# A change to a kernel

A Trainium2 kernel in raw Bass. Each change is traced through the code before it is run; then its result is given, and at the end why.

## The inputs

From the reference program:

~~~python
D_MODEL = 1024
BATCH = 1
SEQ = 512
DEPTH = 2
GRID_W = 64
CTX_LEN = 256
N_EVEN = (DEPTH + 1) // 2
N_ODD = DEPTH // 2
EPS = 1e-6
ROPE_THETA = 10000.0
CONV_K = 5
Q_BLOCK = 128
DN_HEADS = 8
DN_DK = 128
DN_DV = 128
DN_CHUNK = 64
SSD_HEADS = 16
SSD_HEAD_DIM = 64
SSD_GROUPS = 2
SSD_STATE = 128
SSD_CHUNK = 128
SSD_INNER = SSD_HEADS * SSD_HEAD_DIM
DA_HEADS = 8
DA_DIM = 64
MLA_HEADS = 8
MLA_Q_RANK = 512
MLA_KV_RANK = 256
MLA_NOPE = 128
MLA_ROPE = 64
MLA_V = 128
FFN_HIDDEN = ((8 * D_MODEL + 3 * 256 - 1) // (3 * 256)) * 256
DN_QK = DN_HEADS * DN_DK
DN_VW = DN_HEADS * DN_DV
SSD_BC = SSD_GROUPS * SSD_STATE
EV_CONV = 2 * DN_QK + DN_VW + SSD_INNER + 2 * SSD_BC
EV_GATE = DN_VW + SSD_INNER
EV_SMALL = 4 * DN_HEADS + 2 * SSD_HEADS
EV_IN = EV_CONV + EV_GATE + EV_SMALL
EV_CONV_SPLITS = [DN_QK, 2 * DN_QK, 2 * DN_QK + DN_VW, 2 * DN_QK + DN_VW + SSD_INNER, 2 * DN_QK + DN_VW + SSD_INNER + SSD_BC]
EV_MIX = DN_VW + SSD_INNER
DA_QK = DA_HEADS * 2 * DA_DIM
~~~

The reference program's inputs, by name, type and shape:

~~~text
x: float32 [1, 512, 1024]
c: float32 [1, 1024]
ctx: float32 [1, 256, 1024]
c_ctx: float32 [1024]
ada_w: float32 [2, 1024, 6144]
ada_b: float32 [2, 6144]
norm_mix: float32 [2, 1024]
norm_ffn: float32 [2, 1024]
ffn_w_in: float32 [2, 1024, 5632]
ffn_w_out: float32 [2, 2816, 1024]
ev_w_in: float32 [1, 1024, 6720]
ev_conv_w: float32 [1, 5, 4608]
ev_conv_b: float32 [1, 4608]
dn_a_log: float32 [1, 2, 8]
dn_dt_bias: float32 [1, 2, 8]
dn_norm: float32 [1, 128]
ssd_a_log: float32 [1, 2, 16]
ssd_dt_bias: float32 [1, 2, 16]
ssd_d: float32 [1, 16]
ssd_norm: float32 [1, 1024]
ev_w_out: float32 [1, 2048, 1024]
od_w_in: float32 [1, 1024, 3904]
da_q_norm: float32 [1, 64]
da_k_norm: float32 [1, 64]
da_lambda: float32 [1, 4, 64]
da_sub_norm: float32 [1, 128]
mla_q_a_norm: float32 [1, 512]
mla_w_uq: float32 [1, 512, 1536]
mla_kv_a_norm: float32 [1, 256]
mla_w_ukv: float32 [1, 256, 2048]
mla_q_norm: float32 [1, 192]
mla_k_norm: float32 [1, 192]
od_w_out: float32 [1, 2048, 1024]
~~~

## The kernel

This version passes the check below. Parts that the changes do not touch are left out, as marked.

~~~python
import math
from contextlib import ExitStack
import numpy as np
import concourse.bass as bass
from concourse import mybir
P = 128
D = 1024
KD = D // P
LAT = 512
CTX = 256
T = LAT + CTX
NT = T // P
# ... lines 13 to 120 left out
SQUARED = {r: [(k, (0, 1)) for k in range(WHOLE[r])] + [(k, (x,)) for x in range(2) for k in range(WHOLE[r], KD)] for r in (1, 2, 3)}
SQUARED0 = {r: sum(len(SQUARED[x]) for x in range(1, r)) for r in (1, 2, 3)}
ADDED = {r: [(k, parts) for k, parts in SQUARED[r] if 0 < k < KD - 1] for r in (1, 2, 3)}
# ... lines 124 to 130 stand in the diff
          "ss_su": ("rec_su", 20), "ss_ssum": ("dn_ss", 2), "sd_turn": ("dn_x6", 12), "sd_bc": ("dn_y5", 12), "sd_tok": ("dn_kv", 24),
          "sd_gf": ("dn_gg", 10), "sd_e": ("dn_e", 12), "sd_rhs": ("dn_rhs", 24), "sd_rha": ("dn_sq", 4),
          "ss_sq": ("dn_orec", 12), "ss_ln": ("dn_oln", 12), "ss_root": ("dn_og", 12), "sd_high": ("dn_y6", 12),
          "sd_low": ("dn_ot", 12), "sd_cb": ("dn_at", 36), "sd_gm": ("dn_ke", 12), "sd_m": ("rec_acc", 12),
          "sd_yi": ("rec_sd", 16), "ss_t": ("rec_t", 20), "ss_acc": ("rec_o", 24), "ss_s": ("rec_s", 20),
# ... lines 136 to 143 stand in the diff
    v = np.zeros((P, SMALL), np.float32)
    def put(col, src):
        src = np.asarray(src).reshape(-1, P)
        v[:, col:col + src.shape[0]] = src.T
# ... lines 148 to 161 left out
    for col, src in ((V_DAQ, a["da_q_norm"]), (V_DAK, a["da_k_norm"]),
                     (V_MQR, a["mla_q_norm"][:, P:P + 64]), (V_MKR, a["mla_k_norm"][:, P:P + 64])):
# ... lines 164 to 176 left out
    S = schedule()
# ... lines 178 to 211 left out
def ada_blocks(w):
# ... lines 213 to 217 left out
    rows = np.asarray(w).transpose(0, 2, 1).reshape(48, 2, P, D).transpose(0, 2, 1, 3)
# ... lines 219 to 221 left out
def build(nc, a, out, scr):
    f32, f32r = mybir.dt.float32, mybir.dt.float32r
    ALU, ACT, AX = mybir.AluOpType, mybir.ActivationFunctionType, mybir.AxisListType
    ds = bass.ds
    S = schedule()
    whole = ExitStack()
    table = {}
    def sig(name):
        name = SHARED[name][0] if name in SHARED else name
        if name not in table:
            table[name] = whole.enter_context(nc.semaphore(name))
        return table[name]
    def past(name):
        return SHARED[name][1] if name in SHARED else 0
    def tile(stack, name, shape, dt=f32):
        return stack.enter_context(nc.sbuf_tensor(name, [P] + shape, dt))
    with whole:
# ... lines 239 to 256 left out
        ps = whole.enter_context(nc.psum_tensor("ps", [P, 8, 512], f32))
# ... lines 258 to 271 left out
        with ExitStack() as st:
# ... lines 273 to 290 left out
            with ExitStack() as s2:
                Gh, Gl = tile(s2, "Gh", [8, T], f32r), tile(s2, "Gl", [8, T], f32r)
                sgb = [tile(s2, f"sgb{j}", [T]) for j in range(2)]
                hdb = [tile(s2, f"hdb{j}", [T]) for j in range(2)]
                adl = tile(s2, "adl", [2, D])
# ... lines 296 to 302 stand in the diff
        with ExitStack() as st:
            tile(st, "mixed", [96 * 256])
            with ExitStack() as s2:
                mst = [tile(s2, f"mst{j}", [T]) for j in range(4)]
# ... lines 307 to 356 left out
        def place(name, kb, shape, dt=f32):
            with ExitStack() as st:
                if kb:
                    tile(st, f"{name}_at", [256 * kb])
                return tile(st, name, shape, dt)
# ... lines 362 to 371 left out
        cbd = place("cbd", 14, [P + NT * 32])
        cbf, dte = cbd[:, 0:P], cbd[:, P:P + NT * 32].rearrange("p (t n) -> p t n", t=NT)
        grows, heads_of = place("grows", 32, [T], f32r), place("heads_of", 72, [32 * 64], f32r)
        MhL, MhC = place("MhL", 32, [16, LAT], f32r), place("MhC", 80, [16, CTX], f32r)
        MlL, MlC = place("MlL", 64, [8, LAT], f32r), place("MlC", 96, [8, CTX], f32r)
# ... lines 377 to 392 stand in the diff
            for e in ("pe", "act", "dve", "pool"):
                eng.wait_ge(sig(f"{e}_phase"), k)
        def phase_end(eng, name, n=1):
            eng.drain().then_inc(sig(f"{name}_phase"), n)
        def loop(eng, n, body, first=0):
# ... lines 398 to 401 left out
        class Link:
            def __init__(self, eng, name, start=0):
                self.eng, self.sem, self.n = eng, sig(name), start
            def __call__(self, ins):
                self.n = self.n + 1
                ins.then_inc(self.sem, 1)
                self.eng.wait_ge(self.sem, self.n)
        def wide(t, k=KD, w=256):
            return t[:, 0:k * w].rearrange("p (k n) -> p k n", k=k)
        def load_slab(sp, n, i):
            w = width(n, i)
            sp.wait_ge(sig("slab_lo"), 2 * i + n + 1)
            for x in range(2):
                h = slice(x * w // 2, (x + 1) * w // 2)
                src = a["slabs"][n + 2 * i, :, h] if type(i) is int else \
                    a["slabs"][ds(2 * i + n, 1), :, h].rearrange("a p n -> p (a n)")
                sp.dma_start(raw[n % 2][:, h], src).then_inc(sig(f"slab_in{n % 2}"), 16)
# ... lines 419 to 425 left out
        def hi_slab(act, n, i, before=None):
# ... lines 427 to 430 left out
            nc.scalar.activation(Wh[n % 2][:, 0:w], raw[n % 2][:, 0:w], ACT.Copy).then_inc(sig("slab_hi"), 1)
# ... lines 432 to 436 left out
        scr_p = scr["chunks"].rearrange("m p t -> p m t")
        vscr = scr["values"]
        mix_p = scr["mix"].rearrange("m p t -> p m t")
        def product(pe, pair, use, lhs, rhs, k, w, m=P, order=None, ready=None, cols=None, done="gemm_done", span=None):
            if use is not None:
                pe.wait_ge(sig(f"gemm_evac{pair}"), use + 1)
            for s, c in enumerate(order or range(k)):
# ... lines 444 to 447 left out
                for b, at, t0, t1 in cols or ((0, 0, 0, min(w, 512)), (1, 0, 512, w)):
# ... lines 449 to 453 left out
                    last = nc.tensor.matmul(o, lhs(c)[1], rhs(c, t0, t1)[0], start=False, stop=(s == k - 1))
# ... lines 455 to 459 left out
        def pe_wide(pe, name, k, hh, hl, w, ready=None, r=None):
# ... lines 461 to 539 left out
        def pe_fo_split(pe):
            n0, ns, u0, c0 = S["fo02"]
            first, n = sum(GROUPS[:2]), GROUPS[2]
            def chunk(k, j, **more):
# ... lines 544 to 550 left out
                at = (k % 2) * P
# ... lines 552 to 654 left out
            nc.tensor.matmul(ps[:, 5, 384:386], ones, lam[:, 6:8], start=True, stop=True).then_inc(sig("lam_sum"), 1)
# ... lines 656 to 833 left out
        def unit(slot, d, last=NT - 1, first=0):
# ... lines 835 to 841 left out
        def scol(j, c, d, g, h0=0, n=8):
            at = 16 + 16 * d + 8 * g + h0
            return gcol[:, j, c, at:at + n]
        def pe_ssd(pe):
# ... lines 846 to 874 left out
            def within(n):
# ... lines 876 to 880 left out
                for h in range(8):
                    half = slice(64 * (h % 2), 64 * (h % 2) + 64)
# ... lines 883 to 885 left out
            def read(slot, d):
# ... lines 887 to 893 left out
                if n:
                    name, count = read_free(slot, d)
# ... lines 896 to 899 left out
            def spread(slot, d):
# ... lines 901 to 910 left out
                for j in range(4):
                    at = 16 * g + 8 * d + 2 * j
# ... lines 913 to 970 left out
        UNITS = []
        for first, n, w, span, gain, r in ((0, 8, LAT, 64, V_DAQ, 0), (8, 8, T, 64, V_DAK, 1), (36, 1, T, 64, V_MKR, 3),
                                           (16, 8, LAT, P, V_MQN, None), (24, 4, LAT, 64, V_MQR, 2), (28, 8, T, P, V_MKN, None)):
            for m in range(n):
                UNITS.append((first + m, w, span, gain, r, sum(x[4] is not None for x in UNITS)))
        QKV = []
# ... lines 977 to 985 left out
        STORED = [x for x in QKV if x[3] != "latent"]
        ROOTS = [x for x in QKV if x[3] == "unit" or x[3] == "latent" and x[4] in (3, 5)]
        def chunk_width(x):
            return UNITS[x[4]][1] if x[3] == "unit" else T if x[3] == "rows" or x[4] >= 4 else LAT
        def latent(t, k):
            at = LAT * min(k, 4) + T * max(k - 4, 0)
# ... lines 992 to 1029 left out
        def pe_sums(pe, x):
# ... lines 1031 to 1036 left out
            first, last = (True, True) if kind == "unit" else (m in (0, 4), m in (3, 5))
# ... lines 1038 to 1045 left out
            ins.then_inc(sig("un_ss" if kind == "unit" else "la_ss"), 1)
        def pe_qkv1(pe):
            pe.wait_ge(sig("ada_taken"), ADA_ROWED + 64)
            for q, x in enumerate(QKV):
                name, n, cc = x[0:3]
                if name == "uq1" and x[4] == 17:
                    pe.wait_ge(sig("la_lo"), 6)
                    pe.wait_ge(sig("la_hi"), 6)
# ... lines 1054 to 1058 left out
        for hh in range(2):
# ... lines 1060 to 1065 left out
        def group_first(n):
            return 28 * (n // 12) + sum(len(groups_of(m)) for m in range(n % 12))
        def pe_attention(pe):
# ... lines 1069 to 1105 stand in the diff
                if j == 0:
                    pe.wait_ge(sig("at_p"), past("at_p") + 12 * i + n + 1)
                pe.wait_ge(sig("at_pt"), past("at_pt") + 28 * i + g + 1)
                for s_, (b, kt) in enumerate(groups_of(n)[j]):
                    ins = nc.tensor.transpose(ps[:, 6, s_ * P:(s_ + 1) * P], prb[n % 3][:, b, kt * P:(kt + 1) * P], ident)
                ins.then_inc(sig("at_tr"), 1)
            def output(i, n, j):
                g, groups = group_first(n) + j, groups_of(n)
                kind, hh, x = ITEMS[n % 12]
                if j == 0:
                    pe.wait_ge(sig("at_o"), past("at_o") + 12 * i + n + 1)
# ... lines 1117 to 1123 stand in the diff
                                           pT[g % 4][:, y * w // P:(y + 1) * w // P, :], start=(kt == 0), stop=(kt == NT - 1))
                if j == len(groups) - 1:
                    ins.then_inc(sig("at_pv"), 1)
            def turn(i, first, last):
# ... lines 1128 to 1143 left out
            pe.wait_ge(sig("un_sin"), 21)
# ... lines 1145 to 1212 left out
        def act_high(act, r, w, layer, part, k):
            act.wait_ge(sig("mod_done"), 8 * r + k + 1)
            c = 48 * layer + 8 * part + k
            x, dst = mdl[k % 4], mdl[k % 4] if k % 2 else Hh[:, k, :]
# ... lines 1217 to 1224 left out
        def act_square(act, r, j):
            k, parts = SQUARED[r][j]
            t0, t1 = HALVES[r][parts[0]][0], HALVES[r][parts[-1]][1]
            dst = nrs if k == 0 else nsl
            if 0 < k < KD - 1:
                y = ADDED0[r] + ADDED[r].index((k, parts))
                dst = nsq[y % 2]
# ... lines 1232 to 1240 left out
        def act_part_high(act, r, x, k):
            layer, part, _ = NORM_OF[r]
            hh, (t0, t1) = H1h if r == 3 else Hh, HALVES[r][x]
            act.wait_ge(sig("nq_md"), 16 * (r - 1) + 8 * x + k + 1)
            src, bias = nmd[k % 4][:, 0:t1 - t0], mod[:, int(t0 >= LAT), 48 * layer + 8 * part + k:48 * layer + 8 * part + k + 1]
# ... lines 1246 to 1591 left out
        def act_late(act, name, i, jj):
            if name not in LATE:
                return
            u, per, half, _ = late_chunk(name, i, jj)
# ... lines 1596 to 1601 left out
        def act_ffn(act, layer, w):
            for grp, n in enumerate(GROUPS):
                name = f"fi{layer}{grp}"
                def hidden(i, jj, u0):
# ... lines 1606 to 1613 left out
                    elif jj == 0:
                        act.wait_ge(sig("nq_ld"), 16)
                        act.dma_start(adl[:, :, :], a["cond"]).then_inc(sig("small_in"), 16)
                    else:
                        act.wait_ge(sig("small_in"), 64)
# ... lines 1619 to 1621 left out
                if (layer, grp) == (0, 2):
                    act_fo_split(act)
# ... lines 1624 to 1642 stand in the diff
                act.wait_ge(sig("at_tr"), 28 * i + group_first(n) + 8 - len(groups_of(n - 1)) - len(groups_of(n - 2)))
                st, b0 = stat[n % 3], 3 * (n % 2)
                for x in range(2):
                    ins = nc.scalar.activation(prb[n % 3][:, x, :], banks(b0, 3, 2 * T)[:, x * T:(x + 1) * T], ACT.Exp,
                                               bias=st[:, x:x + 1], scale=(64 if kind == "da" else 192) ** -0.5,
# ... lines 1648 to 1654 left out
            def taken(i, n):
                kind, hh, x = ITEMS[n % 12]
                act.wait_ge(sig("at_pv"), past("at_pv") + 12 * i + n + 4)
                w, c = (P, x * P) if kind == "da" else (2 * P, 2 * x * P)
                nc.scalar.activation(att[:, ds(2 * i + (hh if kind == "da" else 8 + hh), 1), c:c + w], ps[:, 7:8, 0:w], ACT.Copy)\
# ... lines 1660 to 1676 stand in the diff
                        copied(k, m, j)
                        if j == 0 and not (first and n == 1):
# ... lines 1679 to 1686 stand in the diff
                turn(i, False, False)
            turn(3, False, True)
# ... lines 1689 to 1693 left out
        def scalar_program(act):
# ... lines 1695 to 1697 left out
            act.wait_ge(sig("small_in"), 32)
            act.wait_ge(sig("ones_set"), 2)
# ... lines 1700 to 1702 left out
            nc.scalar.activation(gWh[:, :], graw[:, :], ACT.Copy).then_inc(sig("gate_hi"), 1)
# ... lines 1704 to 1707 left out
            nc.scalar.activation(grow[0:64, :], pairbank(1, T)[0:64, :], ACT.Copy).then_inc(sig("gate_rows"), 1)
            def gates():
                act.wait_ge(sig("gate_step"), 3)
                nc.scalar.activation(bet[:, :, :], gts[:, :, 0:16], ACT.Exp, scale=-1.0).then_inc(sig("gate_exp"), 1)
                nc.scalar.activation(spw[1][:, :, :], spw[1][:, :, :], ACT.Exp).then_inc(sig("gate_exp"), 1)
                nc.scalar.activation(alog[:, :], alog[:, :], ACT.Exp).then_inc(sig("gate_exp"), 1)
                nc.scalar.activation(lam[:, 2:4], lam[:, 0:2], ACT.Exp).then_inc(sig("gate_exp"), 1)
# ... lines 1715 to 1731 left out
            for s in range(10):
                if s < 8:
# ... lines 1734 to 1736 left out
                    nc.scalar.activation(Ah[:, 8 + s, :], att[:, 8 + s, :], ACT.Copy).then_inc(sig("an_hi"), 1)
# ... lines 1738 to 1745 left out
                if s >= 2:
                    act.wait_ge(sig("an_n"), past("an_n") + s - 1)
                    nc.scalar.activation(Ah[:, s - 2, :], att[:, s - 2, :], ACT.Copy).then_inc(sig("an_hi"), 1)
            act_out(act, "out1", 3)
# ... lines 1750 to 1756 stand in the diff
                w = chunk_width(x)
                act.wait_ge(sig("gemm_done"), chunk + 1)
                if kind == "latent":
                    nc.scalar.activation(latent(Lr, m), pairbank(cc, w), ACT.Copy).then_inc(sig("la_sq"), 1)
                else:
# ... lines 1762 to 1767 left out
                    ins.then_inc(sig("un_raw"), 1)
# ... lines 1769 to 1774 left out
            def rooted(x):
# ... lines 1776 to 1779 left out
                unit = kind == "unit"
                act.wait_ge(sig("un_ss" if unit else "la_ss"), m + 1)
                if y >= 2:
                    v = ROOTS[y - 2]
                    act.wait_ge(sig("un_done" if v[3] == "unit" else "la_n"), v[4] + 1)
                rs = urs[y % 2][:, 0:w]
                nc.scalar.activation(rs, banks(6, 2, w), ACT.Ln, scale=1.0 / (UNITS[m][2] if unit else 512 if m == 3 else 256),
# ... lines 1787 to 1792 stand in the diff
            for q, x in enumerate(QKV):
# ... lines 1794 to 1799 left out
                        act_part_high(act, 2, 1, k)
# ... lines 1801 to 1806 stand in the diff
                        latent_high(k)
# ... lines 1808 to 1816 stand in the diff
                for jj in range(2):
                    if not (last and jj == 1 and not prefetch):
# ... lines 1819 to 1831 left out
        def pool_deltanet(pool, g):
# ... lines 1833 to 1847 left out
            nc.gpsimd.tensor_copy(bpad[:, :, 0:24].rearrange("p d (c x) -> p d c x", c=NT),
                                  bet[:, :, :].rearrange("p c (d x) -> p d c x", d=2)[:, :, :, ds(4 * g, 4)]).then_inc(sig("dn_gg"), 1)
            nc.gpsimd.memset(bpad[:, :, 24:32], 0.0)
            nc.gpsimd.memset(KEc[:, :, 24:32], 0.0).then_inc(sig("dn_z"), 1)
# ... lines 1852 to 1854 left out
            nc.gpsimd.memset(Vall[:, :, :, :].rearrange("p d i n -> p (d i n)"), 0.0).then_inc(sig("dn_z"), 1)
# ... lines 1856 to 1896 left out
        def pool_ssd(pool):
# ... lines 1898 to 1905 left out
            def faded(slot, d):
# ... lines 1907 to 1910 left out
                pool.wait_ge(sig("ss_ch"), past("ss_ch") + READS.index((g, k, d)) + 1)
                h = hst[g][d][:, :].rearrange("p (h n) -> p h n", h=8)
                nc.gpsimd.tensor_tensor(h, h, scol(4, c, d, g).unsqueeze(2).broadcast_to([P, 8, 64]), ALU.mult).then_inc(sig("ss_sd"), 1)
            def scaled(slot, d):
# ... lines 1915 to 1918 left out
                pool.wait_ge(sig("sd_tok"), past("sd_tok") + 2 * SITEMS.index((g, c)) + 2)
                if k:
                    pool.wait_ge(sig("ss_su"), past("ss_su") + UPDATES.index((g, k - 1, d)) + 1)
                at = 16 * d + 8 * g
                nc.gpsimd.tensor_tensor(sxs[g][d][:, :].rearrange("p (h n) -> p h n", h=8),
                                        xtok[:, g, c, :].rearrange("p (h n) -> p h n", h=8),
                                        dte[:, c, at:at + 8].unsqueeze(2).broadcast_to([P, 8, 64]), ALU.mult).then_inc(sig("ss_x"), 1)
# ... lines 1926 to 1936 left out
            for i in range(-1, max(SFIN) + 1):
# ... lines 1938 to 1946 left out
                scaled(i + 1, 0)
# ... lines 1948 to 1971 stand in the diff
            nc.gpsimd.memset(csil[:, :, :], 0.0)
            nc.gpsimd.memset(epsc[:, 0:1], EPS)
            nc.gpsimd.memset(epsc[:, 1:2], P * EPS).then_inc(sig("ones_set"), 1)
            lo_slab(pool, 0, 0)
            pool.wait_ge(sig("gate_hi"), 1)
            nc.gpsimd.tensor_tensor(gWl[:, :], graw[:, :], gWh[:, :].bitcast(f32), ALU.subtract).then_inc(sig("gate_lo"), 1)
# ... lines 1978 to 1982 left out
            for j in range(2):
                for e in (0, 514, 772):
                    nc.gpsimd.memset(ubuf[j][:, e:e + 2], 0.0).then_inc(sig("edges"), 1)
# ... lines 1986 to 1998 left out
            for grp in range(3):
                pool_stage(pool, f"fi0{grp}")
# ... lines 2001 to 2010 stand in the diff
            for s, k in enumerate(ATT_ORDER):
                pool.wait_ge(sig("an_hi"), past("an_hi") + s + 1)
                nc.gpsimd.tensor_tensor(Al[:, k, :], att[:, k, :], Ah[:, k, :].bitcast(f32), ALU.subtract).then_inc(sig("an_lo"), 1)
# ... lines 2014 to 2034 left out
        def dve_gains(dve, r):
            layer, part, gain = NORM_OF[r]
# ... lines 2037 to 2040 left out
        def dve_part(dve, r, x, between=None):
            layer, part, _ = NORM_OF[r]
# ... lines 2043 to 2050 left out
            def low(k):
# ... lines 2052 to 2079 left out
        def dve_late(dve, name, i, jj):
            if name not in LATE:
                return
            u, per, half, call = late_chunk(name, i, jj)
# ... lines 2084 to 2095 left out
            at = slice(0, 2) if per == 2 else slice(jj, jj + 1)
# ... lines 2097 to 2175 left out
        def dve_deltanet(dve, g):
# ... lines 2177 to 2242 left out
            def bank(b):
# ... lines 2244 to 2378 left out
                nc.vector.tensor_tensor(lc, ctx, MhC[:, c, :].bitcast(f32), ALU.subtract).then_inc(sig("mix_lo"), 1)
# ... lines 2380 to 2436 left out
        def dve_added(dve, r, k, x=None):
            parts = (0, 1) if x is None else (x,)
# ... lines 2439 to 2512 left out
        def dve_qkv1(dve):
            def squared(x):
                name, n, cc, kind, m, use, chunk = x
                w, z, e = chunk_width(x), SQUARES.index(x), STORED.index(x)
                dve.wait_ge(sig("un_raw"), m + 1)
# ... lines 2518 to 2520 left out
            def unit(x):
# ... lines 2522 to 2524 left out
                if r is not None:
                    q, t0 = usin, LAT
                    dve.wait_ge(sig("un_raw"), m + 1)
                    if rv:
                        dve.wait_ge(sig("un_sin"), rv)
                    nc.vector.stream_shuffle(ps[:, 5, :], v[:, 0:LAT], [lane ^ 16 for lane in range(32)]).then_inc(sig("un_rot"), 1)
                    if m:
                        dve.wait_ge(sig("un_done"), m)
                    dve.wait_ge(sig("un_rot"), rv + 1)
                    nc.vector.scalar_tensor_tensor(q[:, :], ps[:, 5, :], vec[:, V_SWAP + r:V_SWAP + r + 1], sin, ALU.mult, ALU.mult)\
                        .then_inc(sig("un_sin"), 1)
                    nc.vector.scalar_tensor_tensor(ucos[:, :], v[:, 0:LAT], vec[:, gain:gain + 1], cos, ALU.mult, ALU.mult)\
                        .then_inc(sig("un_cos"), 1)
                    dve.wait_ge(sig("un_sin"), rv + 1)
# ... lines 2539 to 2542 left out
                if r is not None:
                    ins = nc.vector.tensor_tensor(v[:, 0:LAT], q[:, :], rs[:, 0:LAT], ALU.mult)
# ... lines 2545 to 2550 stand in the diff
                    v = latent(Lr, k)
                    w = chunk_width(x)
                    nc.vector.scalar_tensor_tensor(v, v, vec[:, V_QA + k:V_QA + k + 1], urs[ROOTS.index(x) % 2][:, 0:w], ALU.mult, ALU.mult)\
                        .then_inc(sig("la_n"), 1)
            def latent_low(k):
                dve.wait_ge(sig("la_hi"), k + 1)
# ... lines 2557 to 2563 left out
            for q, x in enumerate(QKV):
                name, n, cc, kind, m, use, chunk = x
                if kind == "unit" and m > 16:
# ... lines 2567 to 2572 stand in the diff
                if (name, m) == ("dv1", 3):
# ... lines 2574 to 2579 stand in the diff
                st, b0 = stat[n % 3], 3 * (n % 2)
                dve.wait_ge(sig("at_s"), past("at_s") + 12 * i + n + 1)
                nc.vector.tensor_reduce(st[:, 0:2], banks(b0, 3, 2 * T).rearrange("p (x t) -> p x t", x=2), AX.X, ALU.max)\
                    .then_inc(sig("at_x"), 1)
                dve.wait_ge(sig("at_x"), past("at_x") + 12 * i + n + 1)
                nc.vector.tensor_scalar(st[:, 0:2], st[:, 0:2], -(64 if kind == "da" else 192) ** -0.5, None, ALU.mult)\
                    .then_inc(sig("at_m"), 1)
            def weights(i, n):
# ... lines 2588 to 2593 left out
                if kind == "da":
                    ins.then_inc(sig("at_w"), 1)
                if kind == "ml":
                    nc.vector.tensor_scalar(pr[:, 1, :], pr[:, 1, :], st[:, 5:6], None, ALU.mult).then_inc(sig("at_p"), 1)
                    return
                nc.vector.tensor_scalar(st[:, 5:6], st[:, 5:6], lam[:, 5:6], None, ALU.mult).then_inc(sig("at_w"), 1)
                done = sum(ITEMS[m % 12][0] == "da" for m in range(n % 12)) + 8 * (n // 12) + 1
                dve.wait_ge(sig("at_w"), past("at_w") + i * 16 + 2 * done)
                nc.vector.scalar_tensor_tensor(pr[:, 0, :], pr[:, 1, :], st[:, 5:6], pr[:, 0, :], ALU.mult, ALU.add).then_inc(sig("at_p"), 1)
# ... lines 2603 to 2611 left out
        def vector_program(dve):
# ... lines 2613 to 2617 left out
            dve.wait_ge(sig("small_in"), 32)
# ... lines 2619 to 2660 left out
        def sp_stage(sp, name, start=0):
# ... lines 2662 to 2682 left out
        def sync_program(sp):
# ... lines 2684 to 2732 left out
            for g in range(2):
                sp.dma_start(sz[g][:, :, :], scr_p[:, 4 * g + 44:4 * g + 48, :]).then_inc(sig("sd_z"), 16)
# ... lines 2735 to 2741 left out
            for c in range(4, 8):
                sp.wait_ge(sig("mix_lo"), past("mix_lo") + c - 3)
                sp.dma_start(mst[c % 4][:, :], mix_p[:, c, :]).then_inc(sig(f"mix_in{c % 4}"), 16)
            for g in range(2):
                sp.wait_ge(sig("ss_out"), past("ss_out") + max(n + 1 for n, x in enumerate(FINS) if x[0] == g))
# ... lines 2747 to 2753 left out
            for n in range(n0, S["out1"][0] + 1):
# ... lines 2755 to 2759 left out
                if n == S["uq1"][0] + 1:
                    sp.wait_ge(sig("gemm_done"), S["uq1"][3])
# ... lines 2762 to 2764 left out
                    for x in STORED:
                        if x[1] == S["dv1"][0]:
                            stored(sp, STORED.index(x))
                    head_values(sp, 0, 0, 0)
                if n == S["ukv1"][0] + 2:
                    sp.wait_ge(sig("gemm_done"), S["ukv1"][3])
# ... lines 2771 to 2777 stand in the diff
                        if x[1] == S["ukv1"][0] + 1:
                            stored(sp, STORED.index(x))
# ... lines 2780 to 2791 stand in the diff
                    sp.wait_ge(sig("at_pv"), past("at_pv") + 12 * i + 6 * hh - 3)
                    for x in range(2):
# ... lines 2794 to 2797 left out
            for k in range(KD):
                sp.wait_ge(sig(f"gemm_evac{k % 2}"), u0 + k // 2 + 2)
                sp.dma_start(out[k], xT[:, k, 0:LAT]).then_inc(sig("out_done"), 16)
            sp.wait_ge(sig("out_done"), past("out_done") + 16 * KD)
# ... lines 2802 to 2825 stand in the diff
            name, n, cc, kind, m, use, chunk = x
            e = STORED.index(x)
            if kind == "rows":
                sp.wait_ge(sig(f"gemm_evac{cc}"), use + 2)
# ... lines 2830 to 2838 stand in the diff
        def _(sp):
# ... lines 2840 to 2852 left out
def kernel(**inputs):
# ... lines 2854 to 2864 left out
    for name, arr in packed.items():
        arrays["in_" + name] = np.ascontiguousarray(arr, np.float32)
        a[name] = nc.dram_tensor("in_" + name, arr.shape, f32, kind="ExternalInput").ap()
    out = nc.dram_tensor("out", (KD, P, LAT), f32, kind="ExternalOutput").ap()
# ... lines 2869 to 2874 stand in the diff
    return np.ascontiguousarray(r.results[0]["out"].reshape(D, LAT).T).reshape(1, LAT, D)
~~~

## The check

Each version is built for the chip and then run in the instruction-level simulator with its race detector on. The run must end, and the outputs must be finite and agree with the reference within bounds. A version can fail by a data race, a semaphore race, a deadlock, NaN or inf, wrong values, a read of memory that it has not written, or a refusal by the build. The simulator fills memory that was never written with NaN and refuses most reads of bytes that still belong to an earlier tile.

## Change 1, to the kernel above

~~~diff
--- before.py
+++ after.py
@@ -124,7 +124,7 @@
 ADDED0 = {r: sum(len(ADDED[x]) for x in range(1, r)) for r in (1, 2, 3)}
 SPLIT0 = {r: sum(KD - WHOLE[x] for x in range(1, r)) for r in (1, 2, 3)}
 NORM_OF = {1: (0, 3, V_NFFN), 2: (1, 0, V_NMIX + 8), 3: (1, 3, V_NFFN + 8)}
-SHARED = {"out_done": ("x_in0", 16), "mkr_in": ("x_in2", 16), "dn_z": ("gate_exp", 4), "dn_w": ("edges", 6),
+SHARED = {"out_done": ("x_in0", 16), "kr_in": ("x_in2", 16), "un_hi": ("rstd_ln", 1), "un_lo": ("rstd_done", 1), "uh0": ("sd_in0", 48), "uh1": ("sd_in1", 48), "dn_z": ("gate_exp", 4), "dn_w": ("edges", 6),
           "dn_r6": ("gate_hi", 1), "dn_tx0": ("silu_c", 2), "late_c": ("gate_hi", 3), "dn_tx1": ("gate_rows", 1), "dn_qk": ("gates_done", 1),
           "dn_kc": ("gate_turned", 1), "dn_sv": ("gate_step", 26), "dn_ks": ("gate_lo", 1), "dn_kr": ("lam_step", 1),
           "sd_tr": ("dn_tr", 12), "sd_d": ("dn_d", 12), "sd_y": ("dn_kk", 12), "ss_ch": ("rec_ks", 20),
@@ -136,8 +136,8 @@
           "ss_out": ("rec_r", 20), "ss_x": ("rec_vs", 20), "ss_sd": ("rec_m", 20), "ss_zm": ("rec_ob", 24),
           "sd_dte": ("rec_vn", 24), "ss_ecp": ("dn_x5", 12), "ss_ec": ("dn_xe5", 12), "x_back0": ("ld_dk", 32), "x_back1": ("ld_dq", 32),
           "at_x": ("un_rot", 21), "at_m": ("un_add", 21), "at_s": ("un_ss", 37), "at_r": ("un_rec", 37),
-          "at_q0": ("consts_in", 16), "at_q1": ("small_in", 64), "at_hd": ("mix_hi", 16), "at_ld": ("mix_lo", 16),
-          "at_hm": ("lam_sum", 1), "at_lm": ("ones_set", 2), "at_w": ("un_root", 37), "at_p": ("un_raw", 37), "at_half": ("un_sin", 21), "an_hi": ("la_hi", 6),
+          "da_in0": ("consts_in", 16), "da_in1": ("small_in", 64), "ml_in0": ("mix_hi", 16), "ml_in1": ("lam_sum", 1),
+          "at_w": ("un_root", 37), "at_p": ("un_raw", 37), "at_half": ("un_sin", 21), "an_hi": ("la_hi", 6),
           "an_lo": ("la_lo", 6), "an_n": ("la_n", 6), "an_rec": ("la_rec", 2), "an_root": ("la_root", 2),
           "an_sq": ("la_sq", 6), "an_ss": ("la_ss", 6)}
 def small_vectors(a):
@@ -296,7 +296,8 @@
             with ExitStack() as s2:
                 ebuf = [tile(s2, f"ebuf{j}", [T]) for j in range(4)]
                 usq, urs = ([tile(s2, f"{n}{j}", [T]) for j in range(2)] for n in ("usq", "urs"))
-                tile(s2, "unused", [4096])
+                uh, ul = ([tile(s2, f"{n}{j}", [T], f32r) for j in range(2)] for n in ("uh", "ul"))
+                tile(s2, "unused", [1024])
                 with ExitStack() as s3:
                     Lr = tile(s3, "Lr", [4 * LAT + 2 * T])
                 Ll, Lh = tile(s2, "Ll", [4 * LAT + 2 * T], f32r), tile(s2, "Lh", [4 * LAT + 2 * T], f32r)
@@ -377,16 +378,15 @@
         sx = [xT[:, 4 * g:4 * g + 4, :] for g in range(2)]
         sflat = raws[:, :, :].rearrange("p a n -> p (a n)")
         sB, sC = ([sflat[:, 2048 * x + g * T:2048 * x + (g + 1) * T] for g in range(2)] for x in range(2))
-        aqr, akr = place("aqr", 64, [LAT]), place("akr", 66, [T])
-        mrr, mkrr = place("mrr", 78, [LAT]), place("mkrr", 10, [T])
-        mq, mk = [place("mq0", 2, [LAT]), place("mq1", 90, [LAT])], [place("mk0", 4, [T]), place("mk1", 94, [T])]
-        aqh, aql, akh, akl = ([place(f"{n}{j}", at + (104, 80)[j], [w], f32r) for j in range(2)]
-                              for n, at, w in (("aqh", 0, LAT), ("aql", 2, LAT), ("akh", 4, T), ("akl", 7, T)))
-        mrh, mrl = ([place(f"{n}{j}", at + (120, 90)[j], [w], f32r) for j in range(2)] for n, at, w in (("mrh", 10, LAT), ("mrl", 12, LAT)))
-        krh, krl = place("krh", 134, [T], f32r), place("krl", 137, [T], f32r)
-        av, mv = [place("av0", 69, [T]), place("av1", 140, [T])], [place("mv0", 13, [T]), place("mv1", 143, [T])]
-        prb = [place(f"prb{j}", at, [2, T]) for j, at in enumerate((72, 114, 18))]
-        pT = [place(f"pT{j}", 24 + 2 * j, [4, P]) for j in range(4)]
+        def split(name, kb, shape):
+            return place(f"{name}_in", kb, shape), place(name, kb, shape, f32r)
+        das, dak, dal, mkh, mkl, mqh, mql, mrs = ([split(f"{n}{j}", at + (b0, b1)[j], shape) for j in range(2)] for n, at, b0, b1, shape in (
+            ("das", 0, 64, 80, [2, LAT]), ("dak", 4, 64, 80, [2, T]), ("dal", 10, 64, 80, [T]), ("mkh", 0, 2, 93, [T]), ("mkl", 3, 2, 93, [T]),
+            ("mqh", 0, 10, 99, [LAT]), ("mql", 2, 10, 99, [LAT]), ("mrs", 4, 10, 99, [LAT])))
+        krh, krl = split("krh", 18, [T]), split("krl", 21, [T])
+        av, mv = [place("av0", 77, [T]), place("av1", 138, [T])], [place("mv0", 26, [T]), place("mv1", 29, [T])]
+        prb = [place(f"prb{j}", 120 + 6 * j, [2, T]) for j in range(3)]
+        pT = [place(f"pT{j}", 8 * j, [4, P]) for j in range(4)]
         stats = place("stat", 146, [24])
         stat = [stats[:, 8 * j:8 * j + 8] for j in range(3)]
         def phase_begin(eng, k):
@@ -1069,37 +1069,39 @@
             def scores(i, n):
                 kind, hh, x = ITEMS[n % 12]
                 if x == 0:
-                    low = "at_ld" if kind == "da" else "at_lm"
-                    pe.wait_ge(sig(low), past(low) + 2 * (i + n // 12) + hh + 1)
+                    name, count = (f"da_in{hh}", 144) if kind == "da" else (f"ml_in{hh}", 96)
+                    pe.wait_ge(sig(name), past(name) + count * (i + n // 12) + count)
                     if kind == "ml":
-                        pe.wait_ge(sig(f"at_in{hh}1"), 48 * (i + n // 12) + 48)
+                        pe.wait_ge(sig("kr_in"), past("kr_in") + 48)
                 pe.wait_ge(sig("at_e"), past("at_e") + 12 * i + n + 1)
                 b0 = 3 * (n % 2)
-                def part(b, t0, t1, bank, c, h, l, first, last, rows=slice(0, P)):
-                    tq = slice(x * P, (x + 1) * P) if kind == "da" else slice((2 * x + b) * P, (2 * x + b + 1) * P)
-                    passes = ((h[0], h[1]), (h[0], l[1]), (l[0], h[1]))
-                    return lambda y: nc.tensor.matmul(ps[:, bank, c:c + t1 - t0], passes[y][0][rows, tq], passes[y][1][rows, t0:t1],
-                                                      start=first and y == 0, stop=last and y == 2, skip_group_check=True)
-                def four(h, l, first, last, split):
-                    return [part(b, t0, t1, bank, c, h, l, first and (b, t0) != (0, 512), last,
-                                 slice(64 * b, 64 * b + 64) if split else slice(0, P))
-                            for b, t0, t1, bank, c in ((1, 0, 256, b0 + 1, 256), (0, 0, 512, b0, 0), (0, 512, T, b0 + 1, 0), (1, 256, T, b0 + 2, 0))]
-                if kind == "ml":
-                    for b, t0, t1, bank, c in ((1, 0, 256, b0 + 1, 256), (0, 0, 512, b0, 0), (0, 512, T, b0 + 1, 0), (1, 256, T, b0 + 2, 0)):
-                        nc.tensor.matmul(ps[:, bank, c:c + t1 - t0], mq[hh][:, (2 * x + b) * P:(2 * x + b + 1) * P], mk[hh][:, t0:t1],
-                                         start=((b, t0) != (0, 512)), stop=False, skip_group_check=True)
-                    parts = four((mrh[hh], krh), (mrl[hh], krl), False, True, True)
+                four = ((1, 0, 256, b0 + 1, 256), (0, 0, 512, b0, 0), (0, 512, T, b0 + 1, 0), (1, 256, T, b0 + 2, 0))
+                if kind == "da":
+                    def full(b, tq, t0, t1):
+                        return ((das[hh][1][:, b, tq], dak[hh][1][:, b, t0:t1]),)
+                    def rest(b, tq, t0, t1):
+                        rows = slice(64 * b, 64 * b + 64)
+                        return das[hh][1][rows, b, tq], dal[hh][1][rows, t0:t1]
                 else:
-                    parts = four((aqh[hh], akh[hh]), (aql[hh], akl[hh]), True, True, True)
-                for y in range(3):
-                    ins = parts[0](y)
+                    def full(b, tq, t0, t1):
+                        qh, ql, kh, kl = (t[hh][1] for t in (mqh, mql, mkh, mkl))
+                        return ((qh[:, tq], kh[:, t0:t1]), (qh[:, tq], kl[:, t0:t1]), (ql[:, tq], kh[:, t0:t1]),
+                                (mrs[hh][1][:, tq], krh[1][:, t0:t1]))
+                    def rest(b, tq, t0, t1):
+                        return mrs[hh][1][0:64, tq], krl[1][0:64, t0:t1]
+                def queries(b):
+                    return slice(x * P, (x + 1) * P) if kind == "da" else slice((2 * x + b) * P, (2 * x + b + 1) * P)
+                for b, t0, t1, bank, c in four:
+                    for y, (q, k) in enumerate(full(b, queries(b), t0, t1)):
+                        nc.tensor.matmul(ps[:, bank, c:c + t1 - t0], q, k, start=(y == 0 and (b, t0) != (0, 512)), stop=False,
+                                         skip_group_check=True)
+                for y, (b, t0, t1, bank, c) in enumerate(four):
                     if y == 2:
+                        pe.wait_ge(sig("at_half"), past("at_half") + 12 * i + n + 1)
+                    q, k = rest(b, queries(b), t0, t1)
+                    ins = nc.tensor.matmul(ps[:, bank, c:c + t1 - t0], q, k, start=False, stop=True, skip_group_check=True)
+                    if y == 0:
                         ins.then_inc(sig("at_half"), 1)
-                    parts[1](y)
-                pe.wait_ge(sig("at_half"), past("at_half") + 12 * i + n + 1)
-                for y in range(3):
-                    parts[2](y)
-                    ins = parts[3](y)
                 ins.then_inc(sig("at_s"), 1)
             def turned(i, n, j):
                 g = group_first(n) + j
@@ -1117,7 +1119,7 @@
                 pe.wait_ge(sig("at_pt"), past("at_pt") + 28 * i + g + 2)
                 v_, w = (av, P) if kind == "da" else (mv, 2 * P)
                 if j == 0 and x == 0:
-                    pe.wait_ge(sig(f"at_in{hh}{int(kind == 'ml')}"), (48 if kind == "ml" else 16) * (i + n // 12 + 1))
+                    pe.wait_ge(sig(f"at_in{hh}{int(kind == 'ml')}"), 16 * (i + n // 12 + 1))
                 for y in range(3 if kind == "da" else 2):
                     kt = groups[j][y][1] if kind == "da" else groups[j][2 * y][1]
                     ins = nc.tensor.matmul(ps[:, 7, 0:w], v_[hh][:, kt * P:(kt + 1) * P],
@@ -1624,19 +1626,7 @@
                 else:
                     act_stage(act, f"fo{layer}{grp}", None if layer else lambda i, jj, u0: act_late(act, f"fo0{grp}", i, jj),
                               prefetch=not (layer and grp == 2))
-        def act_high_da(act, i, hh):
-            act.wait_ge(sig("at_q0"), past("at_q0") + 64 * i + 32 * hh + 32)
-            nc.scalar.activation(aqh[hh][:, :], aqr[:, :], ACT.Copy)
-            nc.scalar.activation(akh[hh][:, :], akr[:, :], ACT.Copy).then_inc(sig("at_hd"), 1)
         def act_attention(act):
-            def high_da(i, hh):
-                act_high_da(act, i, hh)
-            def high_kr():
-                act.wait_ge(sig("mkr_in"), past("mkr_in") + 32)
-                nc.scalar.activation(krh[:, :], mkrr[:, :], ACT.Copy)
-            def high_ml(i, hh):
-                act.wait_ge(sig("at_q1"), past("at_q1") + 64 * i + 32 * hh + 32)
-                nc.scalar.activation(mrh[hh][:, :], mrr[:, :], ACT.Copy).then_inc(sig("at_hm"), 1)
             def exps(i, n):
                 kind, hh, x = ITEMS[n % 12]
                 act.wait_ge(sig("at_m"), past("at_m") + 12 * i + n + 1)
@@ -1660,17 +1650,6 @@
                     .then_inc(sig("at_o"), 1)
             def turn(i, first, last):
                 for n in range(12):
-                    if n in (2, 4):
-                        if first and n == 2:
-                            phase_begin(act, 12)
-                            for j in range(4):
-                                act.wait_ge(sig(f"ustore{j}"), 16 * len(STORED[j::4]))
-                        if not first:
-                            act.wait_ge(sig("at_s"), past("at_s") + 12 * i + (-1 if n == 2 else 0))
-                        (high_da if n == 2 else high_ml)(i, 1)
-                    if n in (8, 10) and not last:
-                        act.wait_ge(sig("at_s"), past("at_s") + 12 * i + (5 if n == 8 else 6))
-                        (high_da if n == 8 else high_ml)(i + 1, 0)
                     m = n - 1 if n else 11
                     k = i if n else i - 1
                     for j in range(0 if first and n == 0 else len(groups_of(m))):
@@ -1679,8 +1658,6 @@
                             taken(k if m else k - 1, (m - 1) % 12)
                     if not (last and n == 11):
                         exps(i, n + 1)
-            high_kr()
-            high_ml(0, 0)
             exps(0, 0)
             turn(0, True, False)
             with act.Fori(1, 3) as i:
@@ -1750,7 +1727,16 @@
             act_ffn(act, 1, LAT)
         def stored_free(eng, e):
             if e >= 4:
-                eng.wait_ge(sig(f"ustore{e % 4}"), 16 * (e // 4))
+                x = STORED[e - 4]
+                if x[3] == "unit":
+                    eng.wait_ge(sig("un_lo"), past("un_lo") + x[4] + 1)
+                else:
+                    eng.wait_ge(sig(f"ustore{e % 4}"), 16 * rows_stored(e - 4))
+        def rows_stored(e):
+            return sum(x[3] == "rows" for x in STORED[e % 4:e + 1:4])
+        def high_free(eng, m):
+            if m >= 2:
+                eng.wait_ge(sig(f"uh{m % 2}"), past(f"uh{m % 2}") + 32 * (m // 2))
         def act_qkv1(act):
             def taken(x):
                 name, n, cc, kind, m, use, chunk = x
@@ -1787,6 +1773,13 @@
                                      bias=epsc[:, 0:1]).then_inc(sig("un_root" if unit else "la_root"), 1)
                 rooted_by(act, y)
                 nc.scalar.activation(rs, rs, ACT.Exp, scale=-0.5).then_inc(sig("un_rec" if unit else "la_rec"), 1)
+            def unit_high(x):
+                if x[3] != "unit":
+                    return
+                m, e, w = x[4], STORED.index(x), chunk_width(x)
+                act.wait_ge(sig("un_done"), m + 1)
+                high_free(act, m)
+                nc.scalar.activation(uh[m % 2][:, 0:w], ebuf[e % 4][:, 0:w], ACT.Copy).then_inc(sig("un_hi"), 1)
             def latent_high(k):
                 act.wait_ge(sig("la_n"), k + 1)
                 nc.scalar.activation(latent(Lh, k), latent(Lr, k), ACT.Copy).then_inc(sig("la_hi"), 1)
@@ -1801,6 +1794,8 @@
                 taken(x)
                 if q:
                     rooted(QKV[q - 1])
+                if q > 1:
+                    unit_high(QKV[q - 2])
                 if (kind, m) == ("unit", 16):
                     act.sem_inc(sig("gemm_evac1"), 1)
                     for k in range(4):
@@ -1808,9 +1803,9 @@
                 if (name, m) == ("dv1", 1):
                     for k in (4, 5):
                         latent_high(k)
-                if (n, cc) == (S["uq1"][0] + 4, 0):
-                    act_high_da(act, 0, 0)
             rooted(QKV[-1])
+            unit_high(QKV[-2])
+            unit_high(QKV[-1])
         def pool_stage(pool, name, prefetch=True, first=0):
             n0, ns, _, c0 = S[name]
             def body(i, last):
@@ -1948,24 +1943,6 @@
                 scaled(i + 1, 1)
                 for x in SFIN.get(i, ()):
                     gated(x)
-        def pool_low_da(pool, i, hh):
-            pool.wait_ge(sig("at_hd"), past("at_hd") + 2 * i + hh + 1)
-            nc.gpsimd.tensor_tensor(aql[hh][:, :], aqr[:, :], aqh[hh][:, :].bitcast(f32), ALU.subtract)
-            nc.gpsimd.tensor_tensor(akl[hh][:, :], akr[:, :], akh[hh][:, :].bitcast(f32), ALU.subtract).then_inc(sig("at_ld"), 1)
-        def pool_attention(pool):
-            def low_ml(i, hh):
-                pool.wait_ge(sig("at_hm"), past("at_hm") + 2 * i + hh + 1)
-                if type(i) is int and i + hh == 0:
-                    nc.gpsimd.tensor_tensor(krl[:, :], mkrr[:, :], krh[:, :].bitcast(f32), ALU.subtract)
-                nc.gpsimd.tensor_tensor(mrl[hh][:, :], mrr[:, :], mrh[hh][:, :].bitcast(f32), ALU.subtract).then_inc(sig("at_lm"), 1)
-            low_ml(0, 0)
-            with pool.Fori(0, 3) as i:
-                pool_low_da(pool, i, 1)
-                low_ml(i, 1)
-                pool_low_da(pool, i + 1, 0)
-                low_ml(i + 1, 0)
-            pool_low_da(pool, 3, 1)
-            low_ml(3, 1)
         def gpsimd_program(pool):
             pool.sem_inc(sig("slab_lo"), 2)
             nc.gpsimd.memset(ones, 1.0).then_inc(sig("ones_set"), 1)
@@ -2001,10 +1978,7 @@
                 pool_stage(pool, f"fo0{grp}")
             for name in ("qk1", "lat1", "dv1", "uq1", "ukv1"):
                 pool_stage(pool, name, prefetch=(name != "ukv1"))
-                if name == "uq1":
-                    pool_low_da(pool, 0, 0)
             phase_end(pool, "pool", 9)
-            pool_attention(pool)
             phase_end(pool, "pool")
             phase_begin(pool, 13)
             lo_slab(pool, S["out1"][0], 0)
@@ -2545,6 +2519,14 @@
                 if w > t0:
                     ins = nc.vector.scalar_tensor_tensor(v[:, t0:w], v[:, t0:w], vec[:, gain:gain + 1], rs[:, t0:w], ALU.mult, ALU.mult)
                 ins.then_inc(sig("un_done"), 1)
+            def unit_low(x):
+                if x[3] != "unit":
+                    return
+                m, e, w = x[4], STORED.index(x), chunk_width(x)
+                dve.wait_ge(sig("un_hi"), past("un_hi") + m + 1)
+                high_free(dve, m)
+                nc.vector.tensor_tensor(ul[m % 2][:, 0:w], ebuf[e % 4][:, 0:w], uh[m % 2][:, 0:w].bitcast(f32), ALU.subtract)\
+                    .then_inc(sig("un_lo"), 1)
             def latent_normed(x):
                 dve.wait_ge(sig("la_rec"), x[4] // 2)
                 for k in range(4) if x[4] == 3 else (4, 5):
@@ -2567,6 +2549,8 @@
                     squared(x)
                 if q:
                     ended(QKV[q - 1])
+                if q > 1:
+                    unit_low(QKV[q - 2])
                 if (name, m) == ("dv1", 1):
                     for k in range(4):
                         latent_low(k)
@@ -2574,6 +2558,8 @@
                     for k in (4, 5):
                         latent_low(k)
             ended(QKV[-1])
+            unit_low(QKV[-2])
+            unit_low(QKV[-1])
         def dve_attention(dve):
             def maxima(i, n):
                 kind, hh, x = ITEMS[n % 12]
@@ -2771,7 +2757,8 @@
                     for e in (unit_store(16), unit_store(17), unit_store(25), unit_store(29)):
                         stored(sp, e)
                     for half in range(2):
-                        sp.dma_start(mkrr[64 * half:64 * half + 64, :], scr["chunks"][36, 0:64, :]).then_inc(sig("mkr_in"), 16)
+                        sp.dma_start(krh[0][64 * half:64 * half + 64, :], scr["chunks"][36, 0:64, :]).then_inc(sig("kr_in"), 16)
+                    sp.dma_start(krl[0][0:64, :], scr["lows"][36, 0:64, :]).then_inc(sig("kr_in"), 16)
                     heads_ml(sp, 0, 0)
                 if n == S["ukv1"][0] + 4:
                     for x in STORED:
@@ -2780,12 +2767,14 @@
                     head_values(sp, 0, 0, 1)
             phase_begin(sp, 12)
             for j in range(4):
-                sp.wait_ge(sig(f"ustore{j}"), 16 * len(STORED[j::4]))
+                sp.wait_ge(sig(f"ustore{j}"), 16 * sum(x[3] == "rows" for x in STORED[j::4]))
+            for j in range(2):
+                sp.wait_ge(sig(f"uh{j}"), past(f"uh{j}") + 32 * len(range(j, len(UNITS), 2)))
             heads_da(sp, 0, 1)
             heads_ml(sp, 0, 1)
             for x in range(2):
                 head_values(sp, 0, 1, x)
-            with sp.Fori(1, 4) as i:
+            for i in range(1, 4):
                 for hh in range(2):
                     heads_da(sp, i, hh)
                     heads_ml(sp, i, hh)
@@ -2802,24 +2791,32 @@
         def unit_store(m):
             return [STORED.index(x) for x in STORED if x[3:5] == ("unit", m)][0]
         def stored(sp, e):
-            sp.wait_ge(sig(f"ustore{e % 4}"), 16 * (e // 4 + 1))
-        def head_rows(i, m, w):
-            return scr["chunks"][2 * i + m, :, 0:w] if type(i) is int else scr_p[:, ds(2 * i + m, 1), 0:w].rearrange("p a t -> p (a t)")
+            m = STORED[e][4]
+            if STORED[e][3] == "unit":
+                sp.wait_ge(sig(f"uh{m % 2}"), past(f"uh{m % 2}") + 32 * (m // 2 + 1))
+            else:
+                sp.wait_ge(sig(f"ustore{e % 4}"), 16 * rows_stored(e))
+        def head_rows(name, row, n, w):
+            return scr[name].rearrange("m p t -> (m p) t")[row:row + n, 0:w]
         def heads_da(sp, i, hh):
-            if type(i) is not int or i + hh:
-                sp.wait_ge(sig("at_ld"), past("at_ld") + 2 * i + hh)
-            sp.dma_start(aqr[:, :], head_rows(i, hh, LAT)).then_inc(sig("at_q0"), 16)
-            sp.dma_start(akr[:, :], head_rows(i, hh + 8, T)).then_inc(sig("at_q0"), 16)
+            if i:
+                sp.wait_ge(sig("at_s"), past("at_s") + 12 * i + 6 * hh - 7)
+            row = 2 * P * i + P * hh
+            for b in range(2):
+                for half in range(2):
+                    rows = slice(64 * half, 64 * half + 64)
+                    sp.dma_start(das[hh][0][rows, b, :], head_rows(("chunks", "lows")[half ^ b], row + 64 * b, 64, LAT)).then_inc(sig(f"da_in{hh}"), 16)
+                    sp.dma_start(dak[hh][0][rows, b, :], head_rows("chunks", row + 8 * P + 64 * b, 64, T)).then_inc(sig(f"da_in{hh}"), 16)
+            sp.dma_start(dal[hh][0][:, :], head_rows("lows", row + 8 * P, P, T)).then_inc(sig(f"da_in{hh}"), 16)
         def heads_ml(sp, i, hh):
-            if type(i) is not int or i + hh:
-                sp.wait_ge(sig("at_lm"), past("at_lm") + 2 * i + hh)
-            rows64 = scr["chunks"].rearrange("m p t -> (m p) t")
-            for half in range(2):
-                sp.dma_start(mrr[64 * half:64 * half + 64, :], rows64[ds(24 * P + 128 * i + 64 * hh, 64), 0:LAT]).then_inc(sig("at_q1"), 16)
+            if i:
+                sp.wait_ge(sig("at_s"), past("at_s") + 12 * i + 6 * hh - 6)
+            row = 2 * P * i + P * hh
+            for half, name in enumerate(("chunks", "lows")):
+                sp.dma_start((mqh, mql)[half][hh][0][:, :], head_rows(name, row + 16 * P, P, LAT)).then_inc(sig(f"ml_in{hh}"), 16)
+                sp.dma_start((mkh, mkl)[half][hh][0][:, :], head_rows(name, row + 28 * P, P, T)).then_inc(sig(f"ml_in{hh}"), 16)
+                sp.dma_start(mrs[hh][0][64 * half:64 * half + 64, :], head_rows(name, P * i + 64 * hh + 24 * P, 64, LAT)).then_inc(sig(f"ml_in{hh}"), 16)
         def head_values(sp, i, hh, x):
-            if x:
-                sp.dma_start(mq[hh][:, 0:LAT], head_rows(i, hh + 16, LAT)).then_inc(sig(f"at_in{hh}1"), 16)
-                sp.dma_start(mk[hh][:, 0:T], head_rows(i, hh + 28, T)).then_inc(sig(f"at_in{hh}1"), 16)
             sp.dma_start((av, mv)[x][hh][:, :].rearrange("p (t n) -> p t n", n=P),
                          vscr[x].rearrange("(t p) n -> p t n", p=P)[:, :, ds(256 * i + P * hh, P)]).then_inc(sig(f"at_in{hh}{x}"), 16)
         def store_chunk(sp, x):
@@ -2830,9 +2827,11 @@
                 src = ebuf[e % 4][:, :].rearrange("p (t n) -> p t n", t=3)
                 dst = vscr[int(name == "ukv1")].rearrange("(t p) n -> p t n", p=P)[:, 3 * cc:3 * cc + 3, 256 * (m // 2):256 * (m // 2) + 256]
             else:
-                sp.wait_ge(sig("un_done"), m + 1)
                 first, w = UNITS[m][0:2]
-                src, dst = ebuf[e % 4][:, 0:w], scr["chunks"][first, :, 0:w]
+                for name, t, dst in (("un_hi", uh, "chunks"), ("un_lo", ul, "lows")):
+                    sp.wait_ge(sig(name), past(name) + m + 1)
+                    sp.dma_start(scr[dst][first, :, 0:w], t[m % 2][:, 0:w].bitcast(f32)).then_inc(sig(f"uh{m % 2}"), 16)
+                return
             sp.dma_start(dst, src).then_inc(sig(f"ustore{e % 4}"), 16)
         block = whole.enter_context(nc.Block())
         @block.sync
@@ -2869,6 +2868,7 @@
     kw = {}
     scr = {"chunks": nc.dram_tensor("chunks", (52, P, T), f32, **kw).ap(),
            "values": nc.dram_tensor("values", (2, T, D), f32, **kw).ap(),
+           "lows": nc.dram_tensor("lows", (37, P, T), f32, **kw).ap(),
            "mix": nc.dram_tensor("mix", (16, P, T), f32, **kw).ap()}
     build(nc, a, out, scr)
     r = run_bass_kernel_spmd(nc, [arrays], core_ids=[0])
~~~

### Trace

1. Inventory, in diff order.
- SHARED: `kr_in`, `un_hi`, `un_lo`, `uh0/1`, `da_in0/1`, `ml_in0/1` added; `mkr_in`, `at_q*`, `at_hd/ld/hm/lm` dropped.
- Tiles: `uh`, `ul` (two [T] f32r each); `unused` goes 4096 to 1024.
- Places: `split` pairs `das, dak, dal, mkh, mkl, mqh, mql, mrs, krh, krl`; `av, mv, prb, pT` moved.
- PE: `scores` rewritten (banks b0..b0+2, `at_half`, `at_s`); `at_in{hh}1` count 48 to 16.
- ACT: high copies removed; `stored_free` rewritten; `rows_stored`, `high_free`, `unit_high` added.
- Pool: attention work removed.
- DVE: `unit_low` added.
- SP: `kr_in` loads, new ends of waits, static i loop, `stored`, `head_rows`, `heads_*`, `head_values`, `store_chunk`. DRAM: `lows` (37, P, T).

2. Space. The four new tiles take 4 x 3 = 12 KiB and `unused` falls from 16 to 4 KiB, so the sum is unchanged and `Lr`, `Ll`, `Lh` do not move.

3. Placed ranges in KiB. pT0 0-2, mkh0 2-5, mkl0 5-8, pT1 8-10, mqh0 10-12, mql0 12-14, mrs0 14-16, pT2 16-18, krh 18-21, krl 21-24, pT3 24-26, mv0 26-29, mv1 29-32. Then das0 64-68, dak0 68-74, dal0 74-77, av0 77-80, das1 80-84, dak1 84-90, dal1 90-93, mkh1 93-96, mkl1 96-99, mqh1 99-101, mql1 101-103, mrs1 103-105. Finally prb 120-138, av1 138-141, stat 146. None overlap. Each `split` name gives two tensors at one address, with `_in_at` and `_at` pads, so names are distinct. `pT0` has kb 0 and `if kb` skips the pad.

4. Do these ranges overwrite live layer-1 data? The group `Gh, Gl, sgb, hdb, adl` is 24+24+6+6+8 = 68 KiB, and the `ebuf`..`Lh` group is 12+12+12+4+14+14 = 68 KiB. With the old `aqh0` at 104 written during uq1, a base of 80 is consistent: ebuf 80-92, usq/urs 92-104, uh/ul 104-116, Ll 120-134, Lh 134-148. This base is an inference.
prb0 at 120 would then cover `Ll`, which ukv1 matmuls read. The first `exps` write follows `at_m`, then `at_s`, whose matmul is behind ukv1 on TensorE; the Trainium skill's TensorE page has matmuls finish in program order. That closes it. The 80-105 set is loaded only after `phase_begin(sp, 12)` and the waits for all `uh` stores. The early loads (2-8, 10-16, 18-24, 26-29, 64-80) depend on tiles in left-out lines; old early loads used 2-7, 10-16, 64-72, 78-80. Not decided by printed lines.

5. `uh` and `ul` reuse. For m=2, `high_free` waits `uh0` past+32: both stores of unit 0. For m=3, `uh1` past+32. For m=36, past+576, 18 earlier even units. The low store waited `un_lo`, so DVE's read of `uh` is also finished. No later unit can increment early, because its `un_hi` follows that full count. The end waits use 19 and 18 units, 37 in all, equal to 8+8+1+8+4+8.

6. `ebuf` reuse. `stored_free` for e>=4 waits `un_lo` of unit e-4, and `un_lo` follows `un_hi`, so both readers are done. For rows it waits 16*rows_stored(e-4), counting rows in the same residue up to and including e-4; `store_chunk` increments `ustore` only for rows. The counts agree.

7. Can ACT, DVE and SP lock? ACT step q does taken(q), rooted(q-1), then high(q-2). High(q-2) needs `un_done`, produced at DVE step q-1, which needs rooted(q-2) from ACT step q-1 and, for low(q-3), `un_hi` from ACT step q-1. Both lie behind. DVE low(q-2) at step q needs ACT step q only, and rooted(q-1) needs squares that precede it.
Taken(q) needs low(q-4), from DVE step q-2. No cycle.

8. Does the later store block SP before it loads the needed slab? `un_hi` of chunk q needs gemm q+2 rather than q+1. For the second chunk of a slab both fall in the next slab, and for the first chunk q+2 is the next slab's first. SP waits for unit 29's store at ukv1+2, needing slab ukv1+1, already requested. A lone unit 16 chunk needs dv1's first slab. The store call's exact place is left out, but the printed lag leaves room.

9. Scores, da. `das[:, 0]` has high rows 0-63 and low rows 64-127; `half ^ b` reverses this for b=1; `dak` repeats the high key in both halves. Full gives qh.kh + ql.kh. Rest takes rows 64b, the high part, against `dal`: qh.kl. ml: hh, hl, lh on 128 rows, `mrs` against doubled `krh`, then `krl` rows 0:64. All terms are present once. Unwritten rows 64-127 of `krl` are never read.

10. PSUM flags. The (1,0) piece starts bank b0+1; (0,512) has start False, finds clear bits and overwrites columns 0-255; b0 and b0+2 start themselves. Every rest accumulates. Row tiles: rest y=0 for da uses rows 64-127 in b0+1, y=2 rows 0-63 in the same bank; `at_half` is raised on y=0 and waited before y=2, count 12i+n+1. Full matmuls occupy all row groups, so they cannot run beside a rest matmul. `at_s` sits on the last matmul.

11. Load counts. da: 8+1 DMAs = 144; ml: 6 = 96; kr: 3 = 48; values 16. Waits match. DMA on `ml_in1` starts from `lam_sum` = 1, against the skill's DMA rule that a semaphore be dedicated and 0 at first DMA use; `ml_in0` starts at `mix_hi` 16. The waits count the base exactly (1+96, 16+96) and older users are finished by this phase, so arithmetic holds; whether a check rejects it is not shown.

12. Overwrite waits. By the old ACT waits (12i-1, 12i, 12i+5, 12i+6), da of hh=0 ends at item 4, ml at 5, hh=1 at 10 and 11. For i=1, hh=0: `heads_da` waits 5, `heads_ml` 6; hh=1: 11 and 12. For i=3: 29, 30, 35, 36. Each covers the last reader. The next batch cannot satisfy an earlier wait, since that wait preceded those scores.

13. Removed ACT `phase_begin(act, 12)` protected writes to `aqh1` over `ebuf`. ACT now writes only prb, pT, att and stat, none over 80-116. The Pool's two phase ends still total 10 increments.

14. DRAM. `stored` on units 16, 17, 25, 29 covers both hi and lo before their reads; largest row index 36 fits 37. Matmul reads f32r bytes that DMA wrote through the f32 twin; those values came from f32r outputs, so rounding is right.

15. Forecast. No printed line yields a fault. The riskiest accesses are the early loads into 72-80 and 16-29, not closed by printed lines, and the DMA count on `lam_sum`. The riskiest new access that does close is `uh[m % 2]`, by `high_free`. A pass is the likelier result.

Verdict before the run: it passes the check (chance of passing: 70 in 100).

### Result

The version read memory that it had not written, or went out of bounds.

~~~text
RuntimeError: Attempt to read data for sbuf tensor das0 (id: 227) accessed memory that's potentially conflicting with
  - das0_in (line 237, 
~~~

## Trying a fix

The message refuses a read of `das0`, whose id is 227, because its bytes may conflict with `das0_in`; line 237, likely the allocation in `tile`, belongs to `das0_in`, and the text is cut there. The changed line `return place(f"{name}_in", kb, shape), place(name, kb, shape, f32r)` allocates two tensors at one address. `heads_da` has DMA write `das[hh][0]`, which is `das0_in`, while `full` in `scores` reads `das[hh][1]`, which is `das0`. Nothing ever writes under the name `das0`, so its bytes belong to the twin. A repair can let DMA write float32 without a cast and TensorE read float32r through one tensor. Mending `split` serves `das`, `dak`, `dal`, `mkh`, `mkl`, `mqh`, `mql`, `mrs`, `krh` and `krl` together, since all have the same slip.

~~~diff
--- before.py
+++ after.py
@@ -380,5 +380,6 @@
         sB, sC = ([sflat[:, 2048 * x + g * T:2048 * x + (g + 1) * T] for g in range(2)] for x in range(2))
         def split(name, kb, shape):
-            return place(f"{name}_in", kb, shape), place(name, kb, shape, f32r)
+            t = place(name, kb, shape, f32r)
+            return t[:].bitcast(f32), t
         das, dak, dal, mkh, mkl, mqh, mql, mrs = ([split(f"{n}{j}", at + (b0, b1)[j], shape) for j in range(2)] for n, at, b0, b1, shape in (
             ("das", 0, 64, 80, [2, LAT]), ("dak", 4, 64, 80, [2, T]), ("dal", 10, 64, 80, [T]), ("mkh", 0, 2, 93, [T]), ("mkl", 3, 2, 93, [T]),
~~~

Each load and each matmul now name one tensor, so the ownership conflict goes; addresses, counts and space totals stay. The view keeps float32 on both sides of the SP DMAs, as `store_chunk` does for its source. The main new risk is that the build refuses a float32r matmul operand whose producer wrote float32, which the twin names could have hidden. Early loads over left-out tiles remain a smaller risk. A pass is somewhat likelier than not. Chance of passing: 60 in 100.

The patched version passed the check.

The run confirms that the build takes these float32r matmul operands, which DMAs from `chunks` and `lows` wrote through a float32 view, and that no second fault showed; the patched version was not run on a chip. The patch only quiets the check: bytes, addresses and waits are the same as before, and it gives up nothing. With only the one float32r tensor per name, adding `.bitcast(f32)` to it at each load would do too. Line 237 is the printed `return stack.enter_context(...)` in `tile`.

## Why change 1 failed

The rule is the stated check, which "refuses most reads of bytes that still belong to an earlier tile". In the printed attention code before the change, each operand was written and read under one name. The Trainium skill's SBUF page has an operand as a start address with steps and counts, with no tensor name; the twins fill the same addresses under the same waits, so this refusal by itself points to no harm on a chip.

The trace in hindsight. Step 3 saw the pairs and passed them: "Each `split` name gives two tensors at one address ... so names are distinct." Distinct names were taken as harmless, when they are the failure. Its "None overlap" holds only between one pair and the next; the two tensors of each pair overlap fully. Step 14 came back to it: "Matmul reads f32r bytes that DMA wrote through the f32 twin; those values came from f32r outputs, so rounding is right." It asked only about rounding, not under which name the bytes were written.

The code before the change is no precedent. There `aqh` was written by `nc.scalar.activation(aqh[hh][:, :], aqr[:, :], ACT.Copy)` and `aql` by a `nc.gpsimd.tensor_tensor`, and each was read under the name it was written under.

Step 15's "No printed line yields a fault" is false for the same reason, since the `split` line and the indices 0 and 1 are all printed. It ranked the early loads and the count on `lam_sum` as the open risks. Both stand unchanged in the patched version, so neither failed the check; the DMA count starting from a nonzero `lam_sum` was not run on a chip.

To carry over. When a change places two tensors at one address, for example to give the same bytes two dtypes, check that every read uses the name under which the bytes were last written; this checker refuses most reads through the twin, whereas here a `.bitcast` of one tensor passed.
